# Experts sweep: row-index and record loads moved from the Pool queue to the Activation queue, with a four-deep index buffer

A Trainium2 kernel in raw Bass, reviewed for correctness before it was run.

## The reference

~~~python
import functools
import jax, jax.numpy as jnp
from jax import lax
import numpy as np
D_MODEL = 1024
BATCH = 1
SEQ = 2048
DEPTH = 1
DEC_BATCH = 8
DEC_SEQ = 4
PAST_LEN = 2048
PAGE_SIZE = 128
CHUNK = 128
A_GROUPS = 4
A_WIDTH = D_MODEL // 2
A_GROUP_DIM = A_WIDTH // A_GROUPS
HEAD_DIM = 64
B_HEADS = (D_MODEL // 2) // HEAD_DIM
B_KV_HEADS = 2
B_GROUP = B_HEADS // B_KV_HEADS
WINDOW = 128
ROPE_THETA = 10000.0
N_BRANCH = 2
N_GROUPS = 4
EXPERTS_PER_GROUP = 8
N_EXPERTS = N_GROUPS * EXPERTS_PER_GROUP
TOP_K = 2
EXPERT_HIDDEN = D_MODEL // 4
MOE_BLOCK = 128
EPS = 1e-6
Q_WIDTH = B_HEADS * HEAD_DIM
KV_WIDTH = B_KV_HEADS * HEAD_DIM
PROJ_SPLITS = [A_WIDTH, 2 * A_WIDTH, 2 * A_WIDTH + Q_WIDTH, 2 * A_WIDTH + Q_WIDTH + KV_WIDTH, 2 * A_WIDTH + Q_WIDTH + 2 * KV_WIDTH]
PROJ_COLS = 2 * A_WIDTH + Q_WIDTH + 2 * KV_WIDTH + N_BRANCH * D_MODEL
kernel_name = "gated_parallel_chunkmlp_swa_hmoe_step"
def rms_norm(x, g):
    x32 = x.astype(jnp.float32)
    y = x32 * lax.rsqrt(jnp.mean(x32 * x32, axis=-1, keepdims=True) + EPS)
    return (y * g.astype(jnp.float32)).astype(x.dtype)
def layer_norm(x, g, b):
    x32 = x.astype(jnp.float32)
    mu = jnp.mean(x32, axis=-1, keepdims=True)
    xc = x32 - mu
    y = xc * lax.rsqrt(jnp.mean(xc * xc, axis=-1, keepdims=True) + EPS)
    return (y * g.astype(jnp.float32) + b.astype(jnp.float32)).astype(x.dtype)
def adaln_params(c, w_ada, b_ada):
    m = jax.nn.silu(c) @ w_ada + b_ada
    return [p[:, None, :] for p in jnp.split(m, 6, axis=-1)]
def rope(x, positions):
    half = HEAD_DIM // 2
    inv = jnp.power(jnp.float32(ROPE_THETA), -2.0 * jnp.arange(half, dtype=jnp.float32) / HEAD_DIM)
    ang = positions.astype(jnp.float32)[:, None] * inv[None, :]
    cos = jnp.cos(ang)[:, None, :]
    sin = jnp.sin(ang)[:, None, :]
    x32 = x.astype(jnp.float32)
    x1, x2 = x32[..., :half], x32[..., half:]
    return jnp.concatenate([x1 * cos - x2 * sin, x2 * cos + x1 * sin], axis=-1).astype(x.dtype)
def sink_softmax(s, sink):
    m = jnp.maximum(jnp.max(s, axis=-1, keepdims=True), sink)
    e = jnp.exp(s - m)
    z = jnp.sum(e, axis=-1, keepdims=True) + jnp.exp(sink - m)
    return e / z
def chunk_spatial_gate(u, v_n, w_s, b_s):
    n, l, wd = v_n.shape
    nc = -(-l // CHUNK)
    lp = nc * CHUNK
    vp = jnp.pad(v_n, ((0, 0), (0, lp - l), (0, 0))).reshape(n, nc, CHUNK, A_GROUPS, A_GROUP_DIM)
    w = w_s * jnp.tril(jnp.ones((CHUNK, CHUNK), w_s.dtype))
    mixed = jnp.einsum('gij,ncjgd->ncigd', w, vp) + b_s.T[None, None, :, :, None]
    return u * mixed.reshape(n, lp, wd)[:, :l]
def swa_prompt(q, k, v, sinks):
    n, s_len, _, dh = q.shape
    nb = s_len // WINDOW
    qb = q.reshape(n, nb, WINDOW, B_KV_HEADS, B_GROUP, dh)
    kb = k.reshape(n, nb, WINDOW, B_KV_HEADS, dh)
    vb = v.reshape(n, nb, WINDOW, B_KV_HEADS, dh)
    prev = lambda t: jnp.concatenate([jnp.zeros_like(t[:, :1]), t[:, :-1]], axis=1)
    kk = jnp.concatenate([prev(kb), kb], axis=2)
    vv = jnp.concatenate([prev(vb), vb], axis=2)
    s = jnp.einsum('bnqhgd,bnkhd->bnhgqk', qb, kk).astype(jnp.float32) * (HEAD_DIM ** -0.5)
    qi = jnp.arange(WINDOW)[:, None]
    kj = jnp.arange(2 * WINDOW)[None, :]
    band = (kj >= qi) & (kj <= qi + WINDOW)
    not_first = jnp.arange(nb)[:, None, None] > 0
    valid = band[None] & (not_first | (kj >= WINDOW)[None])
    s = jnp.where(valid[None, :, None, None], s, -jnp.inf)
    sink = sinks.reshape(B_KV_HEADS, B_GROUP).astype(jnp.float32)[None, None, :, :, None, None]
    p = sink_softmax(s, sink)
    o = jnp.einsum('bnhgqk,bnkhd->bnqhgd', p.astype(vv.dtype), vv).reshape(n, s_len, B_HEADS * dh)
    cw = min(WINDOW, s_len)
    return o, k[:, s_len - cw:], v[:, s_len - cw:]
def swa_sample(q, k, v, cache_k, cache_v, sinks):
    n, t_len, _, dh = q.shape
    cw = cache_k.shape[1]
    kk = jnp.concatenate([cache_k.astype(k.dtype), k], axis=1)
    vv = jnp.concatenate([cache_v.astype(v.dtype), v], axis=1)
    qg = q.reshape(n, t_len, B_KV_HEADS, B_GROUP, dh)
    s = jnp.einsum('bqhgd,bkhd->bhgqk', qg, kk).astype(jnp.float32) * (HEAD_DIM ** -0.5)
    q_pos = PAST_LEN + jnp.arange(t_len)
    k_pos = jnp.concatenate([PAST_LEN - cw + jnp.arange(cw), PAST_LEN + jnp.arange(t_len)])
    diff = q_pos[:, None] - k_pos[None, :]
    valid = (diff >= 0) & (diff <= WINDOW)
    s = jnp.where(valid[None, None, None], s, -jnp.inf)
    sink = sinks.reshape(B_KV_HEADS, B_GROUP).astype(jnp.float32)[None, :, :, None, None]
    p = sink_softmax(s, sink)
    o = jnp.einsum('bhgqk,bkhd->bqhgd', p.astype(vv.dtype), vv).reshape(n, t_len, B_HEADS * dh)
    return o, k, v
def hier_route(h, w_rg, b_rg, w_re, b_re):
    lg = (h @ w_rg).astype(jnp.float32) + b_rg.astype(jnp.float32)
    pg = jax.nn.softmax(lg, axis=-1)
    g_sel = jnp.argmax(lg, axis=-1)
    p_top = jnp.take_along_axis(pg, g_sel[:, None], axis=-1)
    le = ((h @ w_re).astype(jnp.float32) + b_re.astype(jnp.float32)).reshape(-1, N_GROUPS, EXPERTS_PER_GROUP)
    le_g = jnp.take_along_axis(le, g_sel[:, None, None], axis=1)[:, 0]
    top_v, top_i = lax.top_k(le_g, TOP_K)
    wts = p_top * jax.nn.softmax(top_v, axis=-1)
    idx = (g_sel[:, None] * EXPERTS_PER_GROUP + top_i).astype(jnp.int32)
    return idx, wts
def routed_experts(h, idx, wts, w_gate, w_up, w_down):
    n, d = h.shape
    a = n * TOP_K
    flat_e = idx.reshape(-1)
    order = jnp.argsort(flat_e).astype(jnp.int32)
    sorted_e = flat_e[order]
    counts = jnp.zeros((N_EXPERTS,), jnp.int32).at[flat_e].add(1)
    padded = (counts + MOE_BLOCK - 1) // MOE_BLOCK * MOE_BLOCK
    pad_end = jnp.cumsum(padded)
    pad_start = pad_end - padded
    seg_start = jnp.cumsum(counts) - counts
    rank = jnp.arange(a, dtype=jnp.int32) - seg_start[sorted_e]
    dest = pad_start[sorted_e] + rank
    n_blocks = -(-a // MOE_BLOCK) + N_EXPERTS
    rows = n_blocks * MOE_BLOCK
    tok_sorted = order // TOP_K
    row_token = jnp.full((rows,), n, jnp.int32).at[dest].set(tok_sorted)
    block_expert = jnp.minimum(jnp.searchsorted(pad_end, jnp.arange(n_blocks, dtype=jnp.int32) * MOE_BLOCK, side='right'), N_EXPERTS - 1)
    h_pad = jnp.concatenate([h, jnp.zeros((1, d), h.dtype)], axis=0)
    xb = h_pad[row_token].reshape(n_blocks, MOE_BLOCK, d)
    def one_group(args):
        xg, e = args
        return (jax.nn.silu(xg @ w_gate[e]) * (xg @ w_up[e])) @ w_down[e]
    yb = lax.map(one_group, (xb, block_expert)).reshape(rows, d)
    y_sorted = yb[dest] * wts.reshape(-1)[order][:, None].astype(h.dtype)
    return jax.ops.segment_sum(y_sorted, tok_sorted, num_segments=n)
def layer_forward(x, c, positions, attn_fn, w_ada, b_ada, norm1_g, w_in, ln_v_g, ln_v_b, w_s, b_s, w_pa, w_pb, w_o, norm2_g, w_rg, b_rg, w_re, b_re, w_gate, w_up, w_down):
    n, l, d = x.shape
    shift1, scale1, gate1, shift2, scale2, gate2 = adaln_params(c, w_ada, b_ada)
    h = rms_norm(x, norm1_g) * (1 + scale1) + shift1
    u, v_a, q, k, v_b, gates = jnp.split(h @ w_in, PROJ_SPLITS, axis=-1)
    u = jax.nn.gelu(u)
    v_n = layer_norm(jax.nn.gelu(v_a), ln_v_g, ln_v_b)
    out_a = chunk_spatial_gate(u, v_n, w_s, b_s)
    q = rope(q.reshape(n, l, B_HEADS, HEAD_DIM), positions)
    k = rope(k.reshape(n, l, B_KV_HEADS, HEAD_DIM), positions)
    v_b = v_b.reshape(n, l, B_KV_HEADS, HEAD_DIM)
    out_b, k_rows, v_rows = attn_fn(q, k, v_b)
    g = jax.nn.sigmoid(gates.astype(jnp.float32)).astype(x.dtype)
    g_a, g_b = jnp.split(g, N_BRANCH, axis=-1)
    merged = g_a * (out_a @ w_pa) + g_b * (out_b @ w_pb)
    x = x + gate1 * (merged @ w_o)
    h2 = (rms_norm(x, norm2_g) * (1 + scale2) + shift2).reshape(n * l, d)
    idx, wts = hier_route(h2, w_rg, b_rg, w_re, b_re)
    y = routed_experts(h2, idx, wts, w_gate, w_up, w_down).reshape(n, l, d)
    x = x + gate2 * y
    return x, k_rows, v_rows, v_n
def setup_inputs(seed: int = 0) -> dict:
    key = jax.random.key(seed)
    ks = jax.random.split(key, 32)
    f32 = jnp.float32
    def nrm(k, shape, scale=1.0):
        return jax.random.normal(k, shape, f32) * scale
    L = DEPTH
    D = D_MODEL
    cw = min(WINDOW, PAST_LEN)
    return {
        'x_prompt': nrm(ks[0], (BATCH, SEQ, D)),
        'x_sample': nrm(ks[1], (DEC_BATCH, DEC_SEQ, D)),
        'cache_k': nrm(ks[2], (L, DEC_BATCH, cw, B_KV_HEADS, HEAD_DIM)),
        'cache_v': nrm(ks[3], (L, DEC_BATCH, cw, B_KV_HEADS, HEAD_DIM)),
        'c_prompt': nrm(ks[4], (BATCH, D)),
        'c_sample': nrm(ks[5], (DEC_BATCH, D)),
        'w_ada': nrm(ks[6], (L, D, 6 * D), 0.5 * D ** -0.5),
        'b_ada': nrm(ks[7], (L, 6 * D), 0.02),
        'norm1_g': 1.0 + nrm(ks[8], (L, D), 0.02),
        'w_in': nrm(ks[9], (L, D, PROJ_COLS), D ** -0.5),
        'ln_v_g': 1.0 + nrm(ks[10], (L, A_WIDTH), 0.02),
        'ln_v_b': nrm(ks[11], (L, A_WIDTH), 0.02),
        'w_s': nrm(ks[12], (L, A_GROUPS, CHUNK, CHUNK), CHUNK ** -0.5),
        'b_s': 1.0 + nrm(ks[13], (L, A_GROUPS, CHUNK), 0.02),
        'attn_sinks': nrm(ks[14], (L, B_HEADS), 0.5),
        'w_pa': nrm(ks[15], (L, A_WIDTH, D), A_WIDTH ** -0.5),
        'w_pb': nrm(ks[16], (L, Q_WIDTH, D), Q_WIDTH ** -0.5),
        'w_o': nrm(ks[17], (L, D, D), D ** -0.5),
        'norm2_g': 1.0 + nrm(ks[18], (L, D), 0.02),
        'w_rg': nrm(ks[19], (L, D, N_GROUPS), D ** -0.5),
        'b_rg': nrm(ks[20], (L, N_GROUPS), 0.01),
        'w_re': nrm(ks[21], (L, D, N_EXPERTS), D ** -0.5),
        'b_re': nrm(ks[22], (L, N_EXPERTS), 0.01),
        'w_gate': nrm(ks[23], (L, N_EXPERTS, D, EXPERT_HIDDEN), D ** -0.5),
        'w_up': nrm(ks[24], (L, N_EXPERTS, D, EXPERT_HIDDEN), D ** -0.5),
        'w_down': nrm(ks[25], (L, N_EXPERTS, EXPERT_HIDDEN, D), EXPERT_HIDDEN ** -0.5),
        'normf_g': 1.0 + nrm(ks[26], (D,), 0.02),
    }
def reference(x_prompt, x_sample, cache_k, cache_v, c_prompt, c_sample, w_ada, b_ada, norm1_g, w_in, ln_v_g, ln_v_b, w_s, b_s, attn_sinks, w_pa, w_pb, w_o, norm2_g, w_rg, b_rg, w_re, b_re, w_gate, w_up, w_down, normf_g):
    xp, xs = x_prompt, x_sample
    pos_p = jnp.arange(xp.shape[1])
    pos_s = PAST_LEN + jnp.arange(xs.shape[1])
    kp_list, vp_list, ks_list, vs_list, cv_list = [], [], [], [], []
    for l in range(DEPTH):
        lw = (w_ada[l], b_ada[l], norm1_g[l], w_in[l], ln_v_g[l], ln_v_b[l], w_s[l], b_s[l], w_pa[l], w_pb[l], w_o[l], norm2_g[l], w_rg[l], b_rg[l], w_re[l], b_re[l], w_gate[l], w_up[l], w_down[l])
        prompt_attn = functools.partial(swa_prompt, sinks=attn_sinks[l])
        sample_attn = functools.partial(swa_sample, cache_k=cache_k[l], cache_v=cache_v[l], sinks=attn_sinks[l])
        xp, kp, vp, _ = layer_forward(xp, c_prompt, pos_p, prompt_attn, *lw)
        xs, k_s, v_s, cv_s = layer_forward(xs, c_sample, pos_s, sample_attn, *lw)
        kp_list.append(kp)
        vp_list.append(vp)
        ks_list.append(k_s)
        vs_list.append(v_s)
        cv_list.append(cv_s)
    y_prompt = rms_norm(xp, normf_g)
    y_sample = rms_norm(xs, normf_g)
    k_prompt = jnp.stack(kp_list)
    v_prompt = jnp.stack(vp_list)
    k_sample = jnp.stack(ks_list)
    v_sample = jnp.stack(vs_list)
    chunk_v_sample = jnp.stack(cv_list)
    return (y_prompt, y_sample, k_prompt, v_prompt, k_sample, v_sample, chunk_v_sample)
_drawn_inputs = setup_inputs
def setup_inputs(seed=0):
    import zlib
    import numpy as np
    out = dict(_drawn_inputs(seed))
    spreads = {}
    factors = {'cache_k': 2.884,
     'norm1_g': 2.69,
     'ln_v_g': 2.686,
     'ln_v_b': 2.755,
     'b_s': 8.0,
     'attn_sinks': 63.882,
     'norm2_g': 5.338,
     'b_rg': 8.0,
     'b_re': 8.0,
     'normf_g': 7.669}
    for name, (base, spread) in spreads.items():
        noise = np.random.default_rng([zlib.crc32(name.encode()), seed]).standard_normal(out[name].shape)
        drawn = base * np.exp(spread * noise) if base else spread * noise
        out[name] = __import__('jax').numpy.asarray(drawn.astype(out[name].dtype))
    for name, factor in factors.items():
        out[name] = (out[name] * factor).astype(out[name].dtype)
    return out
~~~

## The kernel before

This version passed the check below.

Parts that the change does not touch are left out, as marked.

~~~python
from contextlib import ExitStack
import numpy as np
import concourse.bass as bass
from concourse import mybir
F32 = mybir.dt.float32
F32R = mybir.dt.float32r
I32 = mybir.dt.int32
U32 = mybir.dt.uint32
ALU = mybir.AluOpType
ACT = mybir.ActivationFunctionType
AX_X = mybir.AxisListType.X
P = 128
D = 1024
KD = D // P
SEQ = 2048
PAST = 2048
DEC_B, DEC_T = 8, 4
MS = DEC_B * DEC_T
NT = SEQ // P
TOKENS = SEQ + MS
AW = 512
GROUPS_A = 4
HD = 64
NH = 8
NKV = 2
NC = NH // NKV
WIN = 128
N_GROUPS, PER_GROUP = 4, 8
NE = N_GROUPS * PER_GROUP
EH = 256
HALF = HD // 2
EPS = 1e-6
MIX_COLS = 2 * AW + NH * HD + 2 * NKV * HD
GATE_A, GATE_B = MIX_COLS, MIX_COLS + D
MASKED = -1.0e30
REGION = (TOKENS + P - 1) // P * P
MAX_BLOCKS = (2 * TOKENS + NE * P) // P
TABLE = (NE + 1) * REGION + P
ROUTE_STEPS = 18
RING = 4
# ... lines 41 to 50 left out
def constants():
    inv = np.power(10000.0, -2.0 * np.arange(HALF) / HD).astype(np.float32)
    pos = np.concatenate([np.arange(SEQ), np.tile(PAST + np.arange(DEC_T), DEC_B)]).astype(np.float32)
# ... lines 54 to 75 left out
def program(nc, a, outs):
    stack = ExitStack()
    with stack:
        def dram(name, shape, dt=F32):
            return nc.dram_tensor(name, shape, dt).ap()
# ... lines 81 to 93 left out
        kept = {
            "counts": stack.enter_context(nc.sbuf_tensor("expert_counts", [P, NE], F32)),
            "ident": stack.enter_context(nc.sbuf_tensor("identity", [P, P], F32)),
            "c_t": stack.enter_context(nc.sbuf_tensor("silu_c_T", [P, KD, 1 + DEC_B], F32)),
        }
        with ExitStack() as weights_a:
            wa = [weights_a.enter_context(nc.sbuf_tensor(f"w_mix_{x}", [P, KD, MIX_COLS], F32R)) for x in ("hi", "lo")]
# ... lines 101 to 104 left out
        with nc.sbuf_tensor("expert_ring", [P, RING * (GU + DOWN)], F32) as ring:
# ... lines 106 to 108 left out
def tools(nc, ctx):
    def sb(name, shape, dt=F32):
        return ctx.enter_context(nc.sbuf_tensor(name, shape, dt))
# ... lines 112 to 116 left out
    def sem(name):
        used.append(nc.alloc_semaphore(name))
        return used[-1]
    return sb, sem
def wait_apart(eng, sem, value, passed):
    eng.wait_ge(sem, value)
    eng.sem_inc(passed, 1)
def banks(nc, ctx, name):
    return [ctx.enter_context(nc.psum_tensor(f"{name}{n}", [P, 512], F32)) for n in range(8)]
def condition(nc, a, s, kept, wa):
    CH = 256
    NCH = 2 * D // CH
    assert NCH == KD and (SHIFT1, SCALE1) == (0, 1)
    BUFS = 4
    with ExitStack() as ctx:
        sb, sem = tools(nc, ctx)
        ps = banks(nc, ctx, "cond")
        R = 1 + DEC_B
# ... lines 135 to 148 left out
        def _(sp):
# ... lines 150 to 160 left out
            sp.wait_ge(row_ready, NCH + 1)
            sp.dma_start(s["ada"][:, 0:2 * D], rows[:, :]).then_inc(stored, 16)
            sp.wait_ge(stored, 16)
        @block.gpsimd
        def _(pool):
# ... lines 166 to 177 left out
        def _(dve):
            dve.wait_ge(tanhed, 1)
            nc.vector.scalar_tensor_tensor(out=c_rows[:, :], in0=c_tanh[:, :], scalar=1.0, in1=c_rows[:, :],
                                           op0=ALU.add, op1=ALU.mult).then_inc(silued, 1)
            dve.wait_ge(turned, 1)
            nc.vector.tensor_scalar(c_t[:, :, :], ps[0][:, 0:KD * R].rearrange("p (k r) -> p k r", r=R), 0.5, None,
                                    ALU.mult).then_inc(c_ready, 1)
# ... lines 185 to 197 left out
        def _(pe):
            pe.wait_ge(silued, 1)
            pe.wait_ge(ident_in, 16)
            for k in range(KD):
                last = nc.tensor.transpose(ps[0][:, k * R:(k + 1) * R], c_rows[:, k * P:(k + 1) * P],
                                           kept["ident"][0:R, 0:R])
            last.then_inc(turned, 1)
            pe.wait_ge(c_ready, 1)
            for n in range(NCH):
# ... lines 207 to 218 left out
def sweep_mixers(nc, a, s, kept, wa, outs):
    k_prompt, v_prompt, k_sample, v_sample, chunk_v = outs[2:]
    with ExitStack() as ctx:
# ... lines 222 to 277 left out
        smp_turned, smp_scored, smp_dve, smp_max, smp_out = [sem(f"sample_{n}") for n in ("turned", "pe", "dve", "max", "out")]
        passed = sem("waits_passed")
        block = ctx.enter_context(nc.Block())
        S = NT
        def tok(ap, i, m):
            return ap[bass.ds(i * P, m), :] if not isinstance(i, int) else ap[i * P:i * P + m, :]
        ck = mod[:, 0, :].rearrange("p (b d) -> p b d", b=DEC_B)
# ... lines 285 to 294 left out
        def _(sp):
            sp.dma_start(x[:, :], a["x_prompt"][0, 0:P, :]).then_inc(x_in, 16)
            sp.dma_start(mod[:, 0, :], s["ada"][0:1, SCALE1 * D:(SCALE1 + 1) * D].to_broadcast([P, D])).then_inc(mod_in, 16)
            sp.dma_start(mod[:, 1, :], s["ada"][0:1, SHIFT1 * D:(SHIFT1 + 1) * D].to_broadcast([P, D])).then_inc(mod_in, 16)
# ... lines 299 to 342 left out
            def ahead(i):
                sp.wait_ge(h_turned, i)
                sp.dma_start(x[:, :], tok(a["x_prompt"][0], i, P)).then_inc(x_in, 16)
            def angles(i, m):
                sp.wait_ge(k_parts, i)
# ... lines 348 to 363 left out
            sp.wait_ge(h_turned, NT)
            sp.dma_start(x[0:MS, :], a["x_sample"].rearrange("b t d -> (b t) d")).then_inc(x_in, 16)
            for t, src in ((ck, "cache_k"), (cv, "cache_v")):
                sp.dma_start(t, a[src][0].rearrange("b r g d -> r b (g d)")).then_inc(cache_in, 16)
# ... lines 368 to 396 left out
        def _(pool):
# ... lines 398 to 402 left out
            def rms_root(i, m):
                wait_apart(pool, sumsq, i + 1, passed)
                pool.tensor_scalar(tiny[0:m, 1:2], tiny[0:m, 0:1], 1.0 / D, EPS, ALU.mult, ALU.add).then_inc(mean_sq, 1)
                pool.wait_ge(mean_sq, i + 1)
                pool.tensor_tensor(tiny[0:m, 2:3], tiny[0:m, 1:2], half[0:m, :], ALU.pow).then_inc(rrms, 1)
            def ln_root(i, m):
                wait_apart(pool, lnr_in, i + 1, passed)
                pool.tensor_scalar(tiny[0:m, 3:4], stats[0:m, 7:8], EPS, None, ALU.add).then_inc(var_eps, 1)
                pool.wait_ge(var_eps, i + 1)
# ... lines 412 to 429 left out
        def _(act):
            def square(i, m):
                act.wait_ge(x_in, i * 16 + 16)
                nc.scalar.activation(sq[0:m, :], x[0:m, :], ACT.Square, accum_out=tiny[0:m, 0:1]).then_inc(sumsq, 1)
            def high(i, m, first=False):
# ... lines 435 to 466 left out
            def gelu_v(i, m):
                act.wait_ge(v_done, i + 1)
                nc.scalar.activation(v[0:m, :], ps[3][0:m, :], ACT.Gelu_apprx_tanh).then_inc(v_gelu, 1)
            def turned(i, m, first):
                act.wait_ge(qk_turned, i + 1)
                nc.scalar.copy(qT[:, :, 0:m], ps[0][:, :].rearrange("p (k m) -> p k m", m=P)[:, :, 0:m]).then_inc(qT_ready, 1)
# ... lines 473 to 538 left out
        def _(dve):
# ... lines 540 to 576 left out
            def norm_v(i, m, c, between=None):
                dve.wait_ge(v_gelu, i + 1)
                nc.vector.bn_stats(stats[0:m, 0:6], v[0:m, :]).then_inc(d_front, 1)
                wait_apart(dve, d_front, c.next(), passed)
                nc.vector.bn_aggr(stats[0:m, 6:8], stats[0:m, 0:6]).then_inc(lnr_in, 1)
                dve.wait_ge(lnr_in, i + 1)
# ... lines 583 to 866 left out
def sweep_gate_a(nc, a, s, kept):
    with ExitStack() as ctx:
        sb, sem = tools(nc, ctx)
        ps = banks(nc, ctx, "ga")
        KW = KD + 8
# ... lines 872 to 877 left out
        R = 1 + DEC_B
        PARTS = (GATE1, SHIFT2, SCALE2, GATE2)
# ... lines 880 to 890 left out
        bias_in, ada_rows, ada_scaled, ada_stored = sem("ga_bias_in"), sem("ga_ada_rows"), sem("ga_ada_scaled"), sem("ga_ada_stored")
        passed = sem("ga_waits_passed")
        block = ctx.enter_context(nc.Block())
        def slices():
# ... lines 895 to 901 left out
        def _(sp):
# ... lines 903 to 905 left out
            def load_o(i, par, m):
                for n in range(2):
                    src = s["oT"][bass.ds(i, 1), n, :, :].rearrange("o p c -> p (o c)")
                    sp.dma_start(view(ob[:, par, n, :], m, 8).bitcast(F32), view(src, m, 8)).then_inc(tile_in[par], 16)
            def load(i, par, m, before):
                sp.wait_ge(pb_done, before)
                load_h(i, par, m)
                load_o(i, par, m)
# ... lines 914 to 945 left out
        def _(pool):
            def store(i, par, m):
                pool.wait_ge(ma_ready, i + 1)
                pool.dma_start(s["ma"][bass.ds(i * P, m), :], ma[0:m, par, :]).then_inc(stored_ma[par], 16)
                wait_apart(pool, pb_ready, i + 1, passed)
                pool.dma_start(s["pb"][bass.ds(i * P, m), :], pb[0:m, par, :]).then_inc(stored_pb[par], 16)
            with pool.Fori(0, NT // 2) as p:
                for par in range(2):
# ... lines 954 to 983 left out
        def _(dve):
# ... lines 985 to 987 left out
            dve.wait_ge(raw_lo, KW)
            def condition(i, k, half, before):
                if before is not None:
                    wait_apart(dve, ada_done, before, passed)
                nc.vector.tensor_copy(c_now[half][:, :], kept["c_t"][:, bass.ds(k, 1), :].rearrange("p o r -> p (o r)")).then_inc(c_ready, 1)
            def tile(i, par, m, second):
                dve.wait_ge(tanhed, i + 1)
# ... lines 995 to 1023 left out
        def _(pe):
            def product(bank, lhs, k0, nk, m, first):
# ... lines 1026 to 1032 left out
                return last
            def tile(i, par, m, landed, first):
                pe.wait_ge(tile_in[par], landed if not first else 16)
                if not first:
                    pe.wait_ge(tanhed, i)
                product(0, lambda h, k: hb[:, par, (h * KD + k) * P:(h * KD + k) * P + m], 0, KD, m, first).then_inc(gated, 1)
                if first:
                    pe.wait_ge(tile_in[par], landed)
                else:
                    pe.wait_ge(ma_ready, i)
# ... lines 1043 to 1045 left out
                product(4, lambda h, k: ob[:, par, 1, (h * 4 + k) * P:(h * 4 + k) * P + m], KD + 4, 4, m, first).then_inc(pb_done, 1)
            def condition(i, half, landed, first=False, last=False):
                pe.wait_ge(wc_in[half], landed)
                pe.wait_ge(c_ready, i + 1)
                for j in range(4):
# ... lines 1051 to 1065 left out
def sweep_gate_b(nc, a, s, kept):
    with ExitStack() as ctx:
        sb, sem = tools(nc, ctx)
        ps = banks(nc, ctx, "gb")
        KW = 2 * KD
# ... lines 1071 to 1090 left out
        FILL = 3 * TABLE // (2 * P)
# ... lines 1092 to 1110 left out
        stored_x1, stored_h2, scattered, filled = sem("gb_st_x1"), sem("gb_st_h2"), sem("gb_scattered"), sem("gb_filled")
        passed = sem("gb_waits_passed")
        block = ctx.enter_context(nc.Block())
        @block.sync
        def _(sp):
# ... lines 1116 to 1125 left out
            def load_m(i, m, first=False):
                if not first:
                    sp.wait_ge(merged, i)
                sp.dma_start(ma[0:m, :], s["ma"][bass.ds(i * P, m), :]).then_inc(m_in, 16)
                sp.dma_start(pb[0:m, :], s["pb"][bass.ds(i * P, m), :]).then_inc(m_in, 16)
            def load_x(i, m, first=False):
                if not first:
                    wait_apart(sp, h2_ready, i, passed)
                    sp.wait_ge(stored_x1, i * 16)
                src = a["x_prompt"][0, bass.ds(i * P, P), :] if m == P else a["x_sample"].rearrange("b t d -> (b t) d")
                sp.dma_start(x[0:m, :], src).then_inc(x_in, 16)
            def stores(i, m):
                sp.wait_ge(x1_ready, i + 1)
                sp.dma_start(s["x1"][bass.ds(i * P, m), :], x[0:m, :]).then_inc(stored_x1, 16)
                sp.wait_ge(h2_ready, i + 1)
                sp.dma_start(s["h2"][bass.ds(i * P, m), :], h2[0:m, :]).then_inc(stored_h2, 16)
            load_h(0, P, True)
            for k in range(KW):
# ... lines 1144 to 1154 left out
            sp.dma_start(small[:, :], a["small"]).then_inc(const_in, 16)
            sp.dma_start(before[:, :], a["before"]).then_inc(const_in, 16)
            sp.wait_ge(raw_lo, KW)
            load_x(0, P, True)
# ... lines 1159 to 1175 left out
        def _(pool):
            pool.memset(half[:, :], -0.5).then_inc(setup, 1)
            pool.memset(ones[:, :], 1.0).then_inc(setup, 1)
            fields = empty.rearrange("p (c f) -> p c f", f=3)
            pool.memset(fields[:, :, 0:2], 2 * TOKENS).then_inc(setup, 1)
            pool.memset(fields[:, :, 2:3], 0).then_inc(setup, 1)
            pool.memset(kept["counts"][:, :], 0.0).then_inc(setup, 1)
            pool.wait_ge(setup, 5)
            table = s["table"].rearrange("(p n c) f -> p n (c f)", p=P, n=2)
            for n in range(2):
                pool.dma_start(table[:, n, :], empty).then_inc(filled, 16)
            pool.wait_ge(filled, 32)
            def rms(i, m):
                wait_apart(pool, x1_sumsq, i + 1, passed)
                pool.tensor_scalar(tb[0:m, 1:2], tb[0:m, 0:1], 1.0 / D, EPS, ALU.mult, ALU.add).then_inc(mean, 1)
                pool.wait_ge(mean, i + 1)
                pool.tensor_tensor(tb[0:m, 2:3], tb[0:m, 1:2], half[0:m, :], ALU.pow).then_inc(root, 1)
            def scatter(i, m):
                wait_apart(pool, slot_ready, i + 1, passed)
                for k in range(2):
                    pool.indirect_dma_start(out=s["table"], out_offset=bass.IndirectOffsetOnAxis(ap=slots[0:m, k:k + 1], axis=0),
                                            in_=rec[0:m, k, :], in_offset=None).then_inc(scattered, 16)
            rms(0, P)
            with pool.Fori(1, NT) as i:
# ... lines 1200 to 1206 left out
        def _(act):
# ... lines 1208 to 1224 left out
            def square(i, m):
                act.wait_ge(x1_ready, i + 1)
                if not isinstance(i, int) or i > 0:
                    act.wait_ge(h2_turned, i)
                    act.wait_ge(stored_h2, i * 16)
                nc.scalar.activation(h2[0:m, :], x[0:m, :], ACT.Square, accum_out=tb[0:m, 0:1]).then_inc(x1_sumsq, 1)
            def h2_out(i, m):
                act.wait_ge(h2_turned, i + 1)
# ... lines 1233 to 1263 left out
        def _(dve):
# ... lines 1265 to 1290 left out
            def residual(i, m, g):
                dve.wait_ge(o_done, i + 1)
                dve.wait_ge(x_in, i * 16 + 16)
                for n in range(2):
                    at = slice(n * 512, (n + 1) * 512)
# ... lines 1296 to 1299 left out
            def norm(i, m, g):
# ... lines 1301 to 1303 left out
                dve.wait_ge(h2_step, i + 1)
                nc.vector.tensor_tensor(h2[0:m, :], h2[0:m, :], g[0:m, 2, :], ALU.add).then_inc(h2_ready, 1)
            def route(i, m):
                c = Count(i, ROUTE_STEPS)
                def step(instruction):
                    instruction.then_inc(r_step, 1)
                    if c.n == 8:
                        wait_apart(dve, r_step, c.next(), passed)
                    else:
                        dve.wait_ge(r_step, c.next())
# ... lines 1314 to 1466 left out
GU = KD * 2 * EH
DOWN = 2 * D
# ... lines 1469 to 1473 left out
def load_down(sp, a, ring, e, slot, done):
    ww = ring[:, RING * GU + slot * DOWN:RING * GU + (slot + 1) * DOWN].rearrange("p (k c) -> p k c", k=2)
    sp.dma_start(ww, a["w_down"][0, bass.ds(e, 1), :, :].rearrange("o (k p) d -> p (o k) d", p=P)).then_inc(done, 16)
def list_blocks(nc, a, s, kept, w):
    with ExitStack() as ctx:
# ... lines 1479 to 1492 left out
        def _(sp):
            sp.dma_start(small[:, :], a["small"]).then_inc(small_in, 16)
            load_gate_up(sp, a, w, 0, 0, w_in)
            load_down(sp, a, w, 0, 0, w_in)
            sp.wait_ge(listed, 1)
            with nc.allow_non_contiguous_dma(reason="the list of blocks, once"):
                sp.dma_start(s["blocks"].rearrange("f b -> b f"), fi[:, :]).then_inc(stored, 16)
            sp.dma_start(s["cum"], ends_i[0:1, :]).then_inc(stored, 16)
            sp.wait_ge(stored, 32)
            sp.wait_ge(w_in, 48)
        @block.gpsimd
        def _(pool):
            pool.memset(zero[:, :], 0.0).then_inc(zeroed, 1)
        @block.vector
        def _(dve):
            count = [0]
            def step(instruction):
                count[0] += 1
                instruction.then_inc(step_done, 1)
                dve.wait_ge(step_done, count[0])
            dve.wait_ge(small_in, 16)
            dve.wait_ge(zeroed, 1)
            number = small[:, 40:41]
            step(nc.vector.tensor_scalar(n[:, :], kept["counts"][:, :], float(P - 1), None, ALU.add))
            step(nc.vector.tensor_copy(ni[:, :], n[:, :]))
            step(nc.vector.tensor_scalar(ni[:, :], ni[:, :], 7, None, ALU.arith_shift_right))
            step(nc.vector.tensor_copy(n[:, :], ni[:, :]))
            step(nc.vector.tensor_scalar(n[:, :], n[:, :], 1.0, None, ALU.max))
            step(nc.vector.tensor_tensor_scan(ends[:, :], n[:, :], zero[:, :], 0.0, ALU.add, ALU.add))
            step(nc.vector.tensor_copy(ends_i[:, :], ends[:, :]))
            step(nc.vector.tensor_scalar(m[:, 0, :], ends[:, :], number, None, ALU.is_le))
            step(nc.vector.tensor_tensor(m[:, 1, :], m[:, 0, :], ends[:, :], ALU.mult))
            step(nc.vector.tensor_reduce(f[:, 0:1], m[:, 0, :], AX_X, ALU.add))
            step(nc.vector.tensor_reduce(f[:, 1:2], m[:, 1, :], AX_X, ALU.max))
            step(nc.vector.tensor_scalar(f[:, 2:3], f[:, 0:1], float(NE - 1), None, ALU.min))
            step(nc.vector.tensor_tensor(f[:, 3:4], number, f[:, 1:2], ALU.subtract))
            step(nc.vector.tensor_scalar(f[:, 5:6], f[:, 3:4], float(P), None, ALU.mult))
            step(nc.vector.scalar_tensor_tensor(out=f[:, 4:5], in0=f[:, 0:1], scalar=float(REGION), in1=f[:, 5:6], op0=ALU.mult, op1=ALU.add))
            step(nc.vector.tensor_scalar(f[:, 3:4], f[:, 2:3], 1.0, None, ALU.add))
            step(nc.vector.tensor_copy(fi[:, 0:3], f[:, 2:5]))
            step(nc.vector.tensor_scalar(fi[:, 0:1], fi[:, 0:1], RING - 1, None, ALU.bitwise_and))
            nc.vector.tensor_copy(fi[:, 3:4], ends_i[:, NE - 1:NE]).then_inc(listed, 1)
def experts(nc, a, s, kept, w):
    with ExitStack() as ctx:
        sb, sem = tools(nc, ctx)
        ps = banks(nc, ctx, "ex")
        HG = GU // 2
        lists = sb("block_lists", [1, 4 * P], I32)
        ends = sb("block_ends_row", [1, NE], I32)
        idx = sb("row_tokens", [P, 2, 3], I32)
        xg = sb("gathered", [P, 2, D])
        xT = [[sb(f"gathered_T{n}_{part}", [P, KD, P], F32R) for part in ("hi", "lo")] for n in range(2)]
        wg = [[sb(f"gate_up{n}_{part}", [P, GU], F32R) for part in ("hi", "lo")] for n in range(2)]
        th = sb("tanh_e", [P, 2, EH])
        sg = sb("silu_e", [P, 2, EH])
        h = sb("hidden", [P, 2, EH])
        hT = [sb(f"hidden_T{n}", [P, 2, P]) for n in range(2)]
        y = sb("y_block", [P, 2, D])
        rec = sb("row_records", [P, 4, 2], I32)
        lists_in = sem("e_lists_in")
        w_in, w_ready = [sem(f"e_w_in{n}") for n in range(RING)], sem("e_w_ready")
        d_in, d_ready = [sem(f"e_down_in{n}") for n in range(RING)], sem("e_down_ready")
        idx_in, x_in = (sem("e_idx_in0"), sem("e_idx_in1")), (sem("e_x_in0"), sem("e_x_in1"))
        x_turned, xT_hi, xT_lo = sem("e_x_turned"), sem("e_xT_hi"), sem("e_xT_lo")
        w_hi, w_lo = sem("e_w_hi"), sem("e_w_lo")
        gu, tanhed, silued, h_ready, h_turned, hT_ready = [sem(f"e_{n}") for n in ("gate_up", "tanh", "silu", "h", "h_turned", "hT")]
        down, y_out, stored = sem("e_down"), sem("e_y_out"), (sem("e_stored0"), sem("e_stored1"))
        cleared, rec_in = sem("e_x_cleared"), [sem(f"e_rec_in{n}") for n in range(4)]
        passed = sem("e_waits_passed")
        block = ctx.enter_context(nc.Block())
        PAIRS = MAX_BLOCKS // 2
        QUADS = MAX_BLOCKS // 4
        weight = lambda slot: rec[:, slot, 1:2].bitcast(F32)
        def listed(eng, field, b):
            at = field * P + b
            ap = lists[0:1, at:at + 1] if isinstance(at, int) else lists[0:1, bass.ds(at, 1)]
            return eng.value_load(ap, min_val=(0, 1, 0, NE)[field], max_val=(RING - 1, NE, TABLE - P, MAX_BLOCKS)[field])
        @block.sync
        def _(sp):
            sp.dma_start(lists[:, :], s["blocks"].rearrange("f b -> (f b)").unsqueeze(0)).then_inc(lists_in, 16)
            sp.dma_start(ends[:, :], s["cum"]).then_inc(lists_in, 16)
            def arrived(slot, times):
                sp.wait_ge(w_in[slot], times * 32)
                sp.sem_inc(w_ready, 1)
            def down_arrived(slot, times):
                sp.wait_ge(d_in[slot], times * 16)
                sp.sem_inc(d_ready, 1)
            def last_block(at):
                return sp.value_load(ends[0:1, at:at + 1] if isinstance(at, int) else ends[0:1, bass.ds(at, 1)], min_val=1, max_val=MAX_BLOCKS)
            sp.sem_inc(w_ready, 1)
            sp.sem_inc(d_ready, 1)
            sp.wait_ge(x_in[0], 16)
            load_gate_up(sp, a, w, 1, 1, w_in[1])
            load_down(sp, a, w, 1, 1, d_in[1])
            sp.wait_ge(x_in[1], 16)
            load_gate_up(sp, a, w, 2, 2, w_in[2])
            load_down(sp, a, w, 2, 2, d_in[2])
            arrived(1, 1)
            down_arrived(1, 1)
            load_gate_up(sp, a, w, 3, 3, w_in[3])
            load_down(sp, a, w, 3, 3, d_in[3])
            assert RING == 4
            sp.wait_ge(lists_in, 32)
            def next_down(n, older):
                wait_apart(sp, down, last_block(n - RING - 2), passed)
                load_down(sp, a, w, n - 2, older, d_in[older])
            def expert(g, slot, first=False):
                n, older = g * RING + slot, (slot - 2) % RING
                arrived(older, g + slot // (RING - 1))
                if not first or slot >= 2:
                    down_arrived(slot, g if slot else g - 1)
                wait_apart(sp, w_lo, last_block(n - RING) * 2, passed)
                load_gate_up(sp, a, w, n, slot, w_in[slot])
                if not first or slot >= 2:
                    next_down(n, older)
            for slot in range(RING):
                expert(1, slot, first=True)
            with sp.Fori(2, NE // RING) as g:
                for slot in range(RING):
                    expert(g, slot)
            for slot in range(2):
                arrived(slot + 2, NE // RING)
                down_arrived(slot, NE // RING if slot else NE // RING - 1)
                next_down(NE + slot, slot + 2)
            for slot in (2, 3):
                down_arrived(slot, NE // RING)
        @block.gpsimd
        def _(pool):
            pool.wait_ge(lists_in, 32)
            pool.wait_ge(cleared, 1)
            def gather(b, par, n, first=False):
                if not first:
                    wait_apart(pool, x_turned, b - 1, passed)
                row = listed(pool, 2, b)
                pool.dma_start(idx[:, par, :], s["table"][bass.ds(row, P), :]).then_inc(idx_in[par], 16)
                wait_apart(pool, idx_in[par], n * 16 + 16, passed)
                pool.indirect_dma_start(out=xg[:, par, :], out_offset=None, in_=s["h2"],
                                        in_offset=bass.IndirectOffsetOnAxis(ap=idx[:, par, 0:1].bitcast(U32), axis=0),
                                        bounds_check=TOKENS - 1, oob_is_err=False).then_inc(x_in[par], 16)
            def records(b, slot, before):
                if before is not None:
                    wait_apart(pool, stored[slot % 2], before, passed)
                row = listed(pool, 2, b)
                pool.dma_start(rec[:, slot, :], s["table"][bass.ds(row, P), 1:3]).then_inc(rec_in[slot], 16)
            def scatter(b, slot):
                wait_apart(pool, y_out, b + 1, passed)
                pool.indirect_dma_start(out=s["y2"], out_offset=bass.IndirectOffsetOnAxis(ap=rec[:, slot, 0:1].bitcast(U32), axis=0),
                                        in_=y[:, slot % 2, :], in_offset=None,
                                        bounds_check=2 * TOKENS - 1, oob_is_err=False).then_inc(stored[slot % 2], 16)
            def step(b, slot, n, before):
                gather(b + 2, slot % 2, n)
                records(b + 1, (slot + 1) % 4, before)
                scatter(b - 1, (slot - 1) % 4)
            gather(0, 0, 0, True)
            gather(1, 1, 0, True)
            records(0, 0, None)
            records(1, 1, None)
            gather(2, 0, 1)
            total = listed(pool, 3, 0)
            step(1, 1, 1, None)
            step(2, 2, 2, None)
            step(3, 3, 2, 16)
            step(4, 0, 3, 16)
            with pool.Fori(1, QUADS) as q:
                with pool.If(q * 4 < total):
                    step(q * 4 + 1, 1, q * 2 + 1, q * 32)
                    step(q * 4 + 2, 2, q * 2 + 2, q * 32)
                with pool.If(q * 4 + 2 < total):
                    step(q * 4 + 3, 3, q * 2 + 2, q * 32 + 16)
                    step(q * 4 + 4, 0, q * 2 + 3, q * 32 + 16)
            for par in range(2):
                wait_apart(pool, stored[par], (total + 1) // 2 * 16, passed)
        @block.scalar
        def _(act):
            act.wait_ge(lists_in, 32)
            def turned(b, par):
                act.wait_ge(x_turned, b + 1)
                if not isinstance(b, int) or b > 1:
                    act.wait_ge(gu, b - 1)
                for n in range(2):
                    last = nc.scalar.copy(xT[par][0][:, 4 * n:4 * n + 4, :], ps[n][:, :].rearrange("p (k m) -> p k m", m=P))
                last.then_inc(xT_hi, 1)
            def weights(b, par):
                need, slot = listed(act, 1, b), listed(act, 0, b)
                act.wait_ge(w_ready, need)
                if not isinstance(b, int) or b > 1:
                    act.wait_ge(gu, b - 1)
                for n in range(2):
                    nc.scalar.copy(wg[par][0][:, n * HG:(n + 1) * HG], w[:, bass.ds(slot * GU + n * HG, HG)]).then_inc(w_hi, 1)
            def silu(b, par):
                act.wait_ge(gu, b + 1)
                nc.scalar.activation(th[:, par, :], ps[2 + par][:, 0:EH], ACT.Tanh, scale=0.5).then_inc(tanhed, 1)
            def hidden(b, par):
                act.wait_ge(h_turned, b + 1)
                nc.scalar.activation(hT[par][:, :, :], ps[4][:, 0:2 * P].rearrange("p (k m) -> p k m", m=P), ACT.Copy, scale=0.5).then_inc(hT_ready, 1)
            def weigh(b, slot, landed, before):
                act.wait_ge(down, b + 1)
                if before is not None:
                    act.wait_ge(stored[slot % 2], before)
                act.wait_ge(rec_in[slot], landed)
                for n in range(2):
                    last = nc.scalar.activation(y[:, slot % 2, n * 512:(n + 1) * 512], ps[5 + n][:, :], ACT.Copy, scale=weight(slot))
                last.then_inc(y_out, 1)
            weights(0, 0)
            turned(0, 0)
            weights(1, 1)
            silu(0, 0)
            turned(1, 1)
            weights(2, 0)
            total = listed(act, 3, 0)
            def step(b, slot, landed, before):
                par = slot % 2
                hidden(b - 1, 1 - par)
                silu(b, par)
                turned(b + 1, 1 - par)
                weights(b + 2, par)
                weigh(b - 1, (slot - 1) % 4, landed, before)
            step(1, 1, 16, None)
            step(2, 2, 16, None)
            step(3, 3, 16, 16)
            step(4, 0, 16, 16)
            with act.Fori(1, QUADS) as q:
                with act.If(q * 4 < total):
                    step(q * 4 + 1, 1, q * 16 + 16, q * 32)
                    step(q * 4 + 2, 2, q * 16 + 16, q * 32)
                with act.If(q * 4 + 2 < total):
                    step(q * 4 + 3, 3, q * 16 + 16, q * 32 + 16)
                    step(q * 4 + 4, 0, q * 16 + 16, q * 32 + 16)
        @block.vector
        def _(dve):
            nc.vector.memset(xg[:, :, :], 0.0).then_inc(cleared, 1)
            dve.wait_ge(lists_in, 32)
            def turned(b, par):
                dve.wait_ge(xT_hi, b + 1)
                for n in range(2):
                    last = nc.vector.tensor_tensor(xT[par][1][:, 4 * n:4 * n + 4, :], ps[n][:, :].rearrange("p (k m) -> p k m", m=P),
                                                   xT[par][0][:, 4 * n:4 * n + 4, :].bitcast(F32), ALU.subtract)
                last.then_inc(xT_lo, 1)
            def weights(b, par):
                slot = listed(dve, 0, b)
                for n in range(2):
                    at = slice(n * HG, (n + 1) * HG)
                    dve.wait_ge(w_hi, b * 2 + 1 + n)
                    nc.vector.tensor_tensor(wg[par][1][:, at], w[:, bass.ds(slot * GU + n * HG, HG)], wg[par][0][:, at].bitcast(F32),
                                            ALU.subtract).then_inc(w_lo, 1)
            def silu(b, par):
                dve.wait_ge(tanhed, b + 1)
                nc.vector.scalar_tensor_tensor(out=sg[:, par, :], in0=th[:, par, :], scalar=1.0, in1=ps[2 + par][:, 0:EH],
                                               op0=ALU.add, op1=ALU.mult).then_inc(silued, 1)
                dve.wait_ge(silued, b + 1)
                nc.vector.tensor_tensor(h[:, par, :], ps[2 + par][:, EH:2 * EH], sg[:, par, :], ALU.mult).then_inc(h_ready, 1)
            def step(b, par):
                silu(b, par)
                turned(b + 1, 1 - par)
                weights(b + 2, par)
            weights(0, 0)
# ... lines 1749 to 1761 left out
        def _(pe):
            ident = kept["ident"]
            pe.wait_ge(lists_in, 32)
            def turn(b, par, n):
                pe.wait_ge(x_in[par], n * 16 + 16)
                if not isinstance(b, int) or b > 0:
                    pe.wait_ge(xT_lo, b)
# ... lines 1769 to 1814 left out
def combine(nc, a, s, outs):
    y_prompt, y_sample = outs[0], outs[1]
    NB = 4
    with ExitStack() as ctx:
# ... lines 1819 to 1831 left out
        sumsq, mean, root, done = sem("c_sumsq"), sem("c_mean"), sem("c_root"), sem("c_done")
        passed = sem("c_waits_passed")
        block = ctx.enter_context(nc.Block())
        GROUPS = NT // NB
        @block.sync
        def _(sp):
            def load(i, k, m, first=False):
                if not first:
                    sp.wait_ge(summed, i - NB + 1)
                sp.dma_start(x[0:m, k, :], s["x1"][bass.ds(i * P, m), :]).then_inc(x_in[k], 16)
            def store(i, k, dst, m):
                sp.wait_ge(done, i + 1)
                sp.dma_start(dst, o[0:m, k, :]).then_inc(stored[k], 16)
            load(0, 0, P, True)
            sp.dma_start(mods[:, :], s["ada"][0:1, GATE2 * D:].to_broadcast([P, D])).then_inc(const_in, 16)
# ... lines 1847 to 1857 left out
            store(NT, 0, y_sample.rearrange("b t d -> (b t) d"), MS)
            sp.wait_ge(stored[0], 16 * (GROUPS + 1))
            for k in range(1, NB):
                sp.wait_ge(stored[k], 16 * GROUPS)
        @block.gpsimd
        def _(pool):
            pool.memset(half[:, :], -0.5).then_inc(half_ready, 1)
            pool.wait_ge(half_ready, 1)
            def rms(i, k, m):
                wait_apart(pool, sumsq, i + 1, passed)
                pool.tensor_scalar(t[0:m, k, 1:2], t[0:m, k, 0:1], 1.0 / D, EPS, ALU.mult, ALU.add).then_inc(mean, 1)
                pool.wait_ge(mean, i + 1)
# ... lines 1870 to 1875 left out
        def _(act):
            def pairs(i, k, m):
                act.dma_start(g[0:m, k, :, :], s["y2"][bass.ds(i * 2 * P, 2 * m), :].rearrange("(t k) d -> t k d", k=2)).then_inc(g_in[k], 16)
            def tile(i, k, m, first=False):
                if not first:
# ... lines 1881 to 1898 left out
        def _(dve):
            dve.wait_ge(const_in, 16 * 3)
            def add(i, k, m, gate, n, first=False):
                if not first:
                    dve.wait_ge(stored[k], n * 16)
                dve.wait_ge(g_in[k], n * 16 + 16)
                nc.vector.tensor_tensor(o[0:m, k, :], g[0:m, k, 0, :], g[0:m, k, 1, :], ALU.add).then_inc(weighted, 1)
                dve.wait_ge(weighted, i * 2 + 1)
                nc.vector.tensor_tensor(o[0:m, k, :], o[0:m, k, :], gate[0:m, :], ALU.mult).then_inc(weighted, 1)
                dve.wait_ge(x_in[k], n * 16 + 16)
                dve.wait_ge(weighted, i * 2 + 2)
                nc.vector.tensor_tensor(o[0:m, k, :], o[0:m, k, :], x[0:m, k, :], ALU.add).then_inc(summed, 1)
# ... lines 1911 to 1925 left out
_INS = ["x_prompt", "x_sample", "cache_k", "cache_v", "c_prompt", "c_sample", "w_ada", "b_ada", "norm1_g", "w_in", "ln_v_g",
        "ln_v_b", "w_s", "b_s", "attn_sinks", "w_pa", "w_pb", "w_o", "norm2_g", "w_rg", "b_rg", "w_re", "b_re", "w_gate", "w_up",
        "w_down", "normf_g"]
_OUTS = [(1, SEQ, D), (DEC_B, DEC_T, D), (1, 1, WIN, NKV, HD), (1, 1, WIN, NKV, HD), (1, DEC_B, DEC_T, NKV, HD),
         (1, DEC_B, DEC_T, NKV, HD), (1, DEC_B, DEC_T, AW)]
def kernel(**inputs):
# ... lines 1932 to 1937 left out
    for n, v in arrays.items():
        a[n.split("_", 1)[1]] = nc.dram_tensor(n, v.shape, mybir.dt.from_np(v.dtype), kind="ExternalInput").ap()
    outs = [nc.dram_tensor(f"out_{i}", shape, F32, kind="ExternalOutput").ap() for i, shape in enumerate(_OUTS)]
# ... lines 1941 to 1944 left out
~~~

## The change

The experts sweep loads two small pieces of the routing table per block: the token indices for the gather and the destination/weight records for the scatter. Pool used to issue both loads and then wait out the index load's full latency before each gather. The change has the Activation engine issue them as hardware-generated DMAs. Indices are fetched four blocks ahead into a four-slot `idx`, and records two blocks ahead of their use, so Pool only waits, gathers and scatters.

~~~diff
--- before.py
+++ after.py
@@ -1538,9 +1538,9 @@
         ps = banks(nc, ctx, "ex")
         HG = GU // 2
         lists = sb("block_lists", [1, 4 * P], I32)
         ends = sb("block_ends_row", [1, NE], I32)
-        idx = sb("row_tokens", [P, 2, 3], I32)
+        idx = sb("row_tokens", [P, 4, 3], I32)
         xg = sb("gathered", [P, 2, D])
         xT = [[sb(f"gathered_T{n}_{part}", [P, KD, P], F32R) for part in ("hi", "lo")] for n in range(2)]
         wg = [[sb(f"gate_up{n}_{part}", [P, GU], F32R) for part in ("hi", "lo")] for n in range(2)]
         th = sb("tanh_e", [P, 2, EH])
@@ -1551,9 +1551,9 @@
         rec = sb("row_records", [P, 4, 2], I32)
         lists_in = sem("e_lists_in")
         w_in, w_ready = [sem(f"e_w_in{n}") for n in range(RING)], sem("e_w_ready")
         d_in, d_ready = [sem(f"e_down_in{n}") for n in range(RING)], sem("e_down_ready")
-        idx_in, x_in = (sem("e_idx_in0"), sem("e_idx_in1")), (sem("e_x_in0"), sem("e_x_in1"))
+        idx_in, x_in = [sem(f"e_idx_in{n}") for n in range(4)], (sem("e_x_in0"), sem("e_x_in1"))
         x_turned, xT_hi, xT_lo = sem("e_x_turned"), sem("e_xT_hi"), sem("e_xT_lo")
         w_hi, w_lo = sem("e_w_hi"), sem("e_w_lo")
         gu, tanhed, silued, h_ready, h_turned, hT_ready = [sem(f"e_{n}") for n in ("gate_up", "tanh", "silu", "h", "h_turned", "hT")]
         down, y_out, stored = sem("e_down"), sem("e_y_out"), (sem("e_stored0"), sem("e_stored1"))
@@ -1619,60 +1619,62 @@
         @block.gpsimd
         def _(pool):
             pool.wait_ge(lists_in, 32)
             pool.wait_ge(cleared, 1)
-            def gather(b, par, n, first=False):
+            def gather(b, slot, landed, first=False):
                 if not first:
                     wait_apart(pool, x_turned, b - 1, passed)
-                row = listed(pool, 2, b)
-                pool.dma_start(idx[:, par, :], s["table"][bass.ds(row, P), :]).then_inc(idx_in[par], 16)
-                wait_apart(pool, idx_in[par], n * 16 + 16, passed)
-                pool.indirect_dma_start(out=xg[:, par, :], out_offset=None, in_=s["h2"],
-                                        in_offset=bass.IndirectOffsetOnAxis(ap=idx[:, par, 0:1].bitcast(U32), axis=0),
-                                        bounds_check=TOKENS - 1, oob_is_err=False).then_inc(x_in[par], 16)
-            def records(b, slot, before):
-                if before is not None:
-                    wait_apart(pool, stored[slot % 2], before, passed)
-                row = listed(pool, 2, b)
-                pool.dma_start(rec[:, slot, :], s["table"][bass.ds(row, P), 1:3]).then_inc(rec_in[slot], 16)
+                wait_apart(pool, idx_in[slot], landed, passed)
+                pool.indirect_dma_start(out=xg[:, slot % 2, :], out_offset=None, in_=s["h2"],
+                                        in_offset=bass.IndirectOffsetOnAxis(ap=idx[:, slot, 0:1].bitcast(U32), axis=0),
+                                        bounds_check=TOKENS - 1, oob_is_err=False).then_inc(x_in[slot % 2], 16)
             def scatter(b, slot):
                 wait_apart(pool, y_out, b + 1, passed)
                 pool.indirect_dma_start(out=s["y2"], out_offset=bass.IndirectOffsetOnAxis(ap=rec[:, slot, 0:1].bitcast(U32), axis=0),
                                         in_=y[:, slot % 2, :], in_offset=None,
                                         bounds_check=2 * TOKENS - 1, oob_is_err=False).then_inc(stored[slot % 2], 16)
-            def step(b, slot, n, before):
-                gather(b + 2, slot % 2, n)
-                records(b + 1, (slot + 1) % 4, before)
+            def step(b, slot, landed):
+                gather(b + 2, (slot + 2) % 4, landed)
                 scatter(b - 1, (slot - 1) % 4)
-            gather(0, 0, 0, True)
-            gather(1, 1, 0, True)
-            records(0, 0, None)
-            records(1, 1, None)
-            gather(2, 0, 1)
+            gather(0, 0, 16, True)
+            gather(1, 1, 16, True)
+            gather(2, 2, 16)
             total = listed(pool, 3, 0)
-            step(1, 1, 1, None)
-            step(2, 2, 2, None)
-            step(3, 3, 2, 16)
-            step(4, 0, 3, 16)
+            step(1, 1, 16)
+            step(2, 2, 32)
+            step(3, 3, 32)
+            step(4, 0, 32)
             with pool.Fori(1, QUADS) as q:
                 with pool.If(q * 4 < total):
-                    step(q * 4 + 1, 1, q * 2 + 1, q * 32)
-                    step(q * 4 + 2, 2, q * 2 + 2, q * 32)
+                    step(q * 4 + 1, 1, q * 16 + 16)
+                    step(q * 4 + 2, 2, q * 16 + 32)
                 with pool.If(q * 4 + 2 < total):
-                    step(q * 4 + 3, 3, q * 2 + 2, q * 32 + 16)
-                    step(q * 4 + 4, 0, q * 2 + 3, q * 32 + 16)
+                    step(q * 4 + 3, 3, q * 16 + 32)
+                    step(q * 4 + 4, 0, q * 16 + 32)
             for par in range(2):
                 wait_apart(pool, stored[par], (total + 1) // 2 * 16, passed)
         @block.scalar
         def _(act):
             act.wait_ge(lists_in, 32)
-            def turned(b, par):
+            def tokens(b, slot):
+                row = listed(act, 2, b)
+                act.dma_start(idx[:, slot, :], s["table"][bass.ds(row, P), :]).then_inc(idx_in[slot], 16)
+            def records(b, slot):
+                row = listed(act, 2, b)
+                act.dma_start(rec[:, slot, :], s["table"][bass.ds(row, P), 1:3]).then_inc(rec_in[slot], 16)
+            for n in range(4):
+                tokens(n, n)
+            for n in range(2):
+                records(n, n)
+            def turned(b, slot):
+                par = slot % 2
                 act.wait_ge(x_turned, b + 1)
                 if not isinstance(b, int) or b > 1:
                     act.wait_ge(gu, b - 1)
                 for n in range(2):
                     last = nc.scalar.copy(xT[par][0][:, 4 * n:4 * n + 4, :], ps[n][:, :].rearrange("p (k m) -> p k m", m=P))
                 last.then_inc(xT_hi, 1)
+                tokens(b + 4, slot)
             def weights(b, par):
                 need, slot = listed(act, 1, b), listed(act, 0, b)
                 act.wait_ge(w_ready, need)
                 if not isinstance(b, int) or b > 1:
@@ -1703,11 +1705,12 @@
             def step(b, slot, landed, before):
                 par = slot % 2
                 hidden(b - 1, 1 - par)
                 silu(b, par)
-                turned(b + 1, 1 - par)
+                turned(b + 1, (slot + 1) % 4)
                 weights(b + 2, par)
                 weigh(b - 1, (slot - 1) % 4, landed, before)
+                records(b + 1, (slot + 1) % 4)
             step(1, 1, 16, None)
             step(2, 2, 16, None)
             step(3, 3, 16, 16)
             step(4, 0, 16, 16)
~~~

## The check

The check is the build for the chip, then a run in the instruction-level simulator with its race detector on. The run must end, and the outputs must be finite and agree with the reference within bounds. The ways it can end:

A. it passes
B. a data race: two accesses to the same memory (SBUF, PSUM or DRAM) that nothing orders, a PSUM bank conflict among them
C. a semaphore race: a wait that different increments can meet, or an increment or clear that is not ordered with a wait and can change what the wait sees
D. deadlock or hang: instructions wait on each other for ever, whether the build finds the cycle, the simulator stops, or the run times out
E. NaN or inf turns up in an output or on the way
F. wrong values: finite, but they differ from the reference by more than the check allows
G. a read of memory that was never written or still holds another tile's data, or an access out of bounds
H. the build refuses the kernel: no space, an operand or instruction that the hardware rules do not allow, or a check of the builder such as low-precision accumulation
I. the chip stops the program with an error

## The review, before the run

**`idx` reuse (highest risk).** The Activation engine writes slot b%4, and Pool's gather of block b reads it. The refill `tokens(b + 4, slot)` stands at the end of `turned(b, slot)`, behind `act.wait_ge(x_turned, b + 1)`. PE raises `x_turned` only after its wait on `x_in`, which the gather of b completes, and that gather follows Pool's wait on `idx_in[slot]`. So both the old load and the old read precede the overwrite. The copies sit between the wait and the DMA, but the refill needs only the wait to have passed, not the copies to finish.

**`idx_in` counts.** Block b needs (b//4+1)*16.
- Static part: blocks 0–3 wait for 16 and blocks 4, 5, 6 for 32, as coded.
- Loop: blocks 4q+3, 4q+4, 4q+5, 4q+6 wait for 16q+16, 16q+32, 16q+32, 16q+32, all correct.
- The next increment on a slot is issued only after the previous wait passed, so no wait can be met by a later load.

**`rec` reuse.** Records no longer wait on `stored` themselves. In step b, `records(b + 1, ...)` overwrites the slot of block b-3. Just before it, `weigh(b - 1, ...)` waits on `stored[slot % 2]` for `before`, because y has the same parity reuse.
- Step 3 waits for 16 on `stored[0]`: scatter 0 is done, and record 4 replaces record 0.
- Step 4q+1 waits for 32q: even blocks through 4q-2 are done, and record 4q+2 replaces 4q-2.
- Step 4q+3 waits for 32q+16: scatter 4q is done, and record 4q+4 replaces 4q.
- Steps 1 and 2 fill the fresh slots 2 and 3.

The scale read in `weigh(b-3)` precedes `y_out`, hence the scatter. `rec_in` thresholds still match: one load per block per slot, and the last wait on a slot lies earlier on the same engine. Pool's scatter reads `rec` behind `y_out`, which follows the Activation engine's `rec_in` wait.

**Deadlock.** Gather b+4 needs tokens issued in Activation step b-1, while Pool reaches that gather in step b+2. The first six loads precede `weights(0, 0)`, so SP's wait on `x_in[0]` can be met. Both engines use the same `If` conditions.

**Bounds.** MAX_BLOCKS is 64, so the largest list entry read is 4*15+9 = 69, inside 128. Let T be the total rounded up to even. The loads reach block T+5, at most six past `total`. Their rows are 32*REGION + 6*128 at most, below TABLE-P = 33*REGION. The table is prefilled. `total` is at least 32, so the static steps are valid.

**Build.** `idx` grows by 24 bytes per partition; the listed tensors come to about 208,000 bytes of the about 212,800 usable. Two semaphores are added. There is no cast, so hardware generation is allowed, as the Trainium skill states in "DMA: Bandwidth & Descriptors". The combine sweep already issues dynamically addressed loads from this engine. The extra `listed` calls add register traffic, but the values are short-lived.

**Least trusted place: the end of the block.** Index loads T+3 to T+5 and records T and T+1 are never waited on. The earlier version also left records T and T+1 unwaited, on Pool's queue, and passed. The tail loads write only `idx` and `rec`. With the ring ahead of them, `idx` begins near byte 101,400, likely above everything the combine sweep allocates, and nothing later shown rewrites the table. The last record load starts beside the final 512 KiB scatter, which Pool does wait for, so it should land first. A detector that treats the semaphore release strictly, or a block end that drains only Pool's queue, could still object.

**Values.** Same table rows, same parity, same arithmetic.

Chances: A 73%, B 9%, C 8%, D 3%, E 1%, F 1%, G 2%, H 2%, I 1%.

Forecast: A

## The result

The version failed with a semaphore race.

~~~text
SemaphoreRace: Pool (I-7048) clears semaphore 113:e_idx_in2 from 224 to 0 but is not ordered after these increments of it, which may then land after it:
  Activation (I-5888) (incremented it to 224)
~~~

## The repair

A later version passed the same check. Against the failing version:

~~~diff
--- before.py
+++ after.py
@@ -1715,18 +1715,22 @@
             step(3, 3, 16, 16)
             step(4, 0, 16, 16)
             with act.Fori(1, QUADS) as q:
                 with act.If(q * 4 < total):
                     step(q * 4 + 1, 1, q * 16 + 16, q * 32)
                     step(q * 4 + 2, 2, q * 16 + 16, q * 32)
                 with act.If(q * 4 + 2 < total):
                     step(q * 4 + 3, 3, q * 16 + 16, q * 32 + 16)
                     step(q * 4 + 4, 0, q * 16 + 16, q * 32 + 16)
+            ran = (total + 1) // 2 * 2
+            for slot in range(4):
+                wait_apart(act, idx_in[slot], (ran + (9 - slot)) // 4 * 16, passed)
+                wait_apart(act, rec_in[slot], (ran + (5 - slot)) // 4 * 16, passed)
         @block.vector
         def _(dve):
             nc.vector.memset(xg[:, :, :], 0.0).then_inc(cleared, 1)
             dve.wait_ge(lists_in, 32)
             def turned(b, par):
                 dve.wait_ge(xT_hi, b + 1)
                 for n in range(2):
                     last = nc.vector.tensor_tensor(xT[par][1][:, 4 * n:4 * n + 4, :], ps[n][:, :].rearrange("p (k m) -> p k m", m=P),
                                                    xT[par][0][:, 4 * n:4 * n + 4, :].bitcast(F32), ALU.subtract)
~~~

## Why

**The fault.** On three of the four index semaphores, Activation's loads run past the last wait. `turned(b, slot)` ends with `tokens(b + 4, slot)`, and `step(b, ...)` calls `turned(b + 1, (slot + 1) % 4)`. Let ran be `total` rounded up to even, which is the last step the `If` pairs let run. Activation then issues index loads for blocks 0 to ran+5. Pool's last gather is `gather(b + 2, ...)` with b = ran, so blocks ran+3, ran+4 and ran+5 are loaded and never waited for. Records behave alike: they are loaded up to ran+1, but `weigh(b - 1, ...)` waits only up to ran-1.

**The arithmetic behind the message.** The value 224 is 14 × 16, so slot 2 received blocks 2, 6, ..., 54. With ran+5 at least 54 and below 58, ran is 50 or 52. If it were 52, Pool would have run `step(q * 4 + 4, 0, q * 16 + 32)` with q = 12. That step gathers block 54 and waits for exactly 224, so the clear would be ordered. Hence ran is 50 and `total` is 49 or 50.

Pool's last wait on `e_idx_in2` is then the one for block 50, at 208. Block 54 is issued by `turned(50, 2)` in step 49, the first step of trip q = 12. Its increment from 208 to 224 has no waiter. At the end of the sweep Pool clears the semaphore (by the message; the clearing code is not in the printed lines). The value had already reached 224 by then, but nothing made it so.

**Why slot 2.** Slot 0 ends with block 52, which Pool's step 50 waits for. Slot 1 ends with block 53, which also has no wait of its own. However, `records(49, 1)` was issued after it on the same Activation queue, and step 50's `weigh(49, ...)` waits for that record.

If the checker counts same-queue order, slot 1 is covered and slot 2 is the first one exposed. The same reading explains why the earlier version passed: there `records(b + 1, ...)` preceded `scatter(b - 1, ...)` on Pool's queue, and Pool ended by waiting on `stored`. This is an inference. No run shows the checker's rule.

**The repair.** `ran = (total + 1) // 2 * 2` recomputes the last step. The two `wait_apart(act, ...)` lines then make Activation wait for the full count on every slot:
- Slot s receives (ran + 9 - s)//4 index loads. At ran = 50, slot 2 gives 57//4 = 14, which is 224.
- Slot s receives (ran + 5 - s)//4 records. At ran = 50 that is 13 on each slot, 52 in all.

These waits are for real completion, so they cure the fault. They also order the tail writes into `idx` and `rec` before Activation leaves the sweep. The `idx_in` wait answers the message. The `rec_in` wait closes the same hole for records ran and ran+1, which the tool did not name. Because ran depends on the data, the exposed slots move, so looping over all four is right even where one slot is already covered. The later version passed, so whatever orders Activation's end before Pool's clear is enough.

**Not settled.** Whether the `idx_in` waits alone would pass was not run. Whether stopping the surplus loads would also pass was not run.

## On a chip

Harm is possible. By the Trainium skill ("DMA: Bandwidth & Descriptors") the increments arrive as each DMA engine's data lands, so one delayed past the clear would leave the semaphore above 0 for its next user. In the simulated run the count was already 224 at the clear; nothing shown measures the timing on a chip.

## The review in hindsight

The review named the cause and chose another letter. Its least trusted place says "Index loads T+3 to T+5 and records T and T+1 are never waited on", and it adds that a detector which "treats the semaphore release strictly" could object. C still got only 8%.

Two steps closed the suspicion wrongly. "The earlier version also left records T and T+1 unwaited, on Pool's queue, and passed" was taken as precedent. The queue was what had changed: formerly `records(b + 1, ...)` stood before `scatter(b - 1, ...)` on Pool, whose `stored` counts Pool waits for at the end. On Activation's queue no awaited DMA follows the last loads.

Then "so it should land first" put a guess about timing in the place of an order. Most of the rest of that paragraph asks what memory the tail loads overwrite; what becomes of their semaphores is left to its last sentence.

The code showed the convention. `used.append(nc.alloc_semaphore(name))` keeps a list of each sweep's semaphores. SP's part of this sweep ends with `down_arrived(slot, NE // RING)`, `list_blocks` with `sp.wait_ge(w_in, 48)` and `combine` with `sp.wait_ge(stored[k], 16 * GROUPS)`. Comparing the final count of `idx_in` with its last wait, 224 against 208 on slot 2 in this run, shows the break with it.

## What to carry to other kernels

When loads are prefetched further ahead, count the last increment of each semaphore against the last wait on it, using the data-dependent trip count. Any surplus increment must be ordered before the semaphore is cleared, for example by a closing wait. When a DMA moves to another issuing engine, check again that its last transfers have a wait of their own; on the SP or Activation queue a wait on a later DMA of the same queue does not show that an earlier one has landed if the later one runs on fewer DMA engines. A transfer that will surely have landed by then is not an ordered one.
